# A change to a kernel

A Trainium2 kernel in raw Bass. Each change is traced through the code before it is run; then its result is given, and at the end why.

## The inputs

From the reference program:

~~~python
D_MODEL = 1024
BATCH = 1
SEQ = 1024
DEPTH = 2
DEC_BATCH = 8
DEC_SEQ = 1
PAST_LEN = 512
PAGE_SIZE = 128
N_A_LAYERS = DEPTH // 2
N_B_LAYERS = DEPTH - N_A_LAYERS
CHUNK = 128
CM_EXPAND = 2
CM_WIDTH = CM_EXPAND * D_MODEL
CM_GROUPS = 8
CM_GROUP_DIM = CM_WIDTH // CM_GROUPS
FA_HEAD_DIM = 64
FA_HEADS = D_MODEL // FA_HEAD_DIM
FA_WIDTH = FA_HEADS * FA_HEAD_DIM
Q_BLOCK = 128
DEEPNORM_ALPHA = (2.0 * DEPTH) ** 0.25
DEEPNORM_BETA = (8.0 * DEPTH) ** -0.25
FORGET_BIAS_INIT = 2.0
LN_EPS = 1e-5
kernel_name = 'hybrid_gmlp_fox_yoco_step'
~~~

The reference program's inputs, by name, type and shape:

~~~text
x_prompt: float32 [1, 1024, 1024]
x_sample: float32 [8, 1, 1024]
c_prompt: float32 [1, 1024]
c_sample: float32 [8, 1024]
cache_k: float32 [40, 128, 16, 64]
cache_v: float32 [40, 128, 16, 64]
cache_logf: float32 [40, 128, 16]
page_table: int32 [8, 4]
w_ada: float32 [2, 1024, 3072]
b_ada: float32 [2, 3072]
ln_g: float32 [2, 1024]
ln_b: float32 [2, 1024]
cm_w_in: float32 [1, 1024, 6144]
cm_b_in: float32 [1, 6144]
cm_ln_v_g: float32 [1, 2048]
cm_ln_v_b: float32 [1, 2048]
cm_w_s: float32 [1, 8, 128, 128]
cm_b_s: float32 [1, 8, 128]
cm_w_out: float32 [1, 2048, 1024]
cm_b_out: float32 [1, 1024]
kv_w: float32 [1024, 2064]
kv_b: float32 [2064]
fa_w_in: float32 [1, 1024, 2048]
fa_b_in: float32 [1, 2048]
fa_w_out: float32 [1, 1024, 1024]
fa_b_out: float32 [1, 1024]
~~~

## The kernel

This version passes the check below. Parts that the changes do not touch are left out, as marked.

~~~python
from contextlib import ExitStack
import concourse.bass as bass
from concourse import mybir
F32 = mybir.dt.float32
F32R = mybir.dt.float32r
BF16 = mybir.dt.bfloat16
I32 = mybir.dt.int32
ACT = mybir.ActivationFunctionType
ALU = mybir.AluOpType
AX = mybir.AxisListType
P = 128
D = 1024
KB = D // P
T = 1024
TT = T // P
NS = 8
TA = T + NS
TH = TA // 3
W = 2 * D
WB = W // P
H = 16
HD = 64
NP = 4
PAST = NP * P
HALF = 512
# ... lines 26 to 29 left out
U_V, U_ZU, U_OUT, U_F, U_B, U_FA = 0, WB, 3 * WB, 4 * WB, 4 * WB + 1, 4 * WB + 1 + 4 * KB
U_FS = U_FA + KB
N_UNITS = U_FS
COLS = {}
# ... lines 34 to 36 left out
    COLS[_name] = (_n, _k)
    _n += _k
N_COLS = _n
def wait(eng, sem, value):
    if isinstance(value, int) and value <= 0:
        return
    eng.wait_ge(sem, value)
def settle(eng, sem):
    eng.sem_inc(sem, 1)
def trunk(nc, units, w_ada, c_t, x_t, cols_d, ws_t, bs_row, ln_rows, table, cache_k, cache_v, cache_f,
          y_out, ys_out, k_out, v_out, f_out, kqv_s_out, vn_out):
    ctx = ExitStack()
    with ctx:
        sems = {}
        def S(name):
            if name not in sems:
                sems[name] = ctx.enter_context(nc.semaphore(name))
            return sems[name]
        BASE = 16512
        R1 = BASE
        R2 = R1 + 2 * KB * TA * 4
        RW = R2 + WB * TA * 4
        R3 = RW + 6 * 4096
        RC = R3 + 45216
        def at(name, shape, dt, offset):
            return nc.alloc_sbuf_tensor_at(name, shape, dt, offset=offset)
        const_end = [RC]
        def const(name, shape, dt=F32):
# ... lines 65 to 71 left out
        raw = at("raw", [P, 2, KB, P], F32, RW)
# ... lines 73 to 89 left out
        bs_b = at("bs_b", [P, KB, P], F32, R3 + 28736)
# ... lines 91 to 116 left out
        fp = at("fp", [H, TA], F32, R3)
        fe = at("fe", [H, TA], F32, R3 + 20480)
        f_ones = at("f_ones", [H, T], F32, R3 + 28672)
        fc = at("fc", [H, T], F32, R3 + 12288)
# ... lines 121 to 140 stand in the diff
        cols = const("cols", [P, N_COLS])
        ident = const("ident", [P, P])
        identb = const("identb", [P, P], BF16)
        ones = const("ones", [P, P])
# ... lines 145 to 151 left out
        sq = const("sq", [P, WB, NS])
        sgS = const("sgS", [P, WB, NS])
        rS = const("rS", [P, KB, NS])
        x1S = const("x1S", [P, KB, 9])
        hS = const("hS", [P, KB, 9])
        kqvzS = const("kqvzS", [P, 4, KB, 9])
# ... lines 158 to 163 left out
        hbz = const("hbz", [P, WB])
# ... lines 165 to 174 left out
        otmp = const("otmp", [P, HD])
        hbz2 = const("hbz2", [P, 1])
# ... lines 177 to 188 stand in the diff
            return cols[:, a:a + n] if i is None else cols[:, a + i:a + i + 1]
        def col_at(name, i):
            a, _ = COLS[name]
            return cols[:, bass.ds(a + i, 1)] if not isinstance(i, int) else col(name, i)
        def wide(ap, n):
            return ap.rearrange("p (a o) -> p a o", o=1).broadcast_to([ap.shape[0], ap.shape[1], n])
        def over(ap, n):
            return ap.rearrange("p (o b) -> p o b", o=1).broadcast_to([ap.shape[0], n, ap.shape[1]])
# ... lines 197 to 203 stand in the diff
            return bank(3 * s + t)[:, 0:TH]
        def thirds(eng_op, s, sb, *rest):
# ... lines 206 to 210 left out
        scr_q = nc.dram_tensor("scr_q", [NS, D], F32, kind="Internal").ap()
        block = ctx.enter_context(nc.Block())
        @block.sync
        def _(sp):
            sp.dma_start(cT[:, :, :], c_t).then_inc(S("c_in"), 16)
            sp.dma_start(cols[:, :], cols_d).then_inc(S("cols_in"), 16)
            for a in (8, 0):
                for i in range(4):
                    sp.dma_start(ada_first[:, a + 2 * i:a + 2 * i + 2, :, :],
                                 w_ada[a + 2 * i:a + 2 * i + 2, :, :, :].rearrange("u p k c -> p u k c"))\
# ... lines 221 to 227 stand in the diff
                sp.dma_start(raw[:, slot, :, :], units[u, :, :, :]).then_inc(S(f"raw_in{slot}"), 16)
            load(0, 0)
            load(1, 1)
            with sp.Fori(0, WB // 2 - 1) as i:
# ... lines 232 to 256 left out
            def load_b(m, s):
                wait(sp, S("mm"), 3 * m - 5)
# ... lines 259 to 267 left out
            for b in range(KB):
                if b == 0:
                    sp.wait_ge(S("mm"), 12 * KB - 5)
                if b == 1:
                    sp.wait_ge(S("mm"), 12 * KB - 2)
                load(U_FA + b, (U_FA + b) % 2)
                if b == 0:
                    sp.wait_ge(S("v_hl"), KB)
                    sp.wait_ge(S("pv_done"), 16 * KB)
                if b >= 2:
                    sp.wait_ge(S("r2_ready"), 2 * b - 2)
                sp.wait_ge(S("scr_x_out0"), 16 * TT // 2)
                sp.wait_ge(S("scr_x_out1"), 16 * TT // 2)
                sp.dma_start(xb2[:, b % 2, :], scr_x[b, :, :]).then_inc(S(f"xb2_in{b % 2}"), 16)
# ... lines 282 to 300 stand in the diff
            sp.wait_ge(S("y_out0"), 16 * TT // 2)
            sp.wait_ge(S("y_out1"), 16 * TT // 2)
            sp.wait_ge(S("ys_ready"), 1)
            sp.dma_start(ys_out, rS[:, :, :]).then_inc(S("ys_out"), 16)
            sp.wait_ge(S("ys_out"), 16)
        @block.gpsimd
        def _(pool):
            g = nc.gpsimd
            g.memset(ident[:, :], 1.0).then_inc(S("pc"), 1)
            g.memset(ones[:, :], 1.0).then_inc(S("pc"), 1)
# ... lines 311 to 313 left out
            g.memset(maskp[:, :], 1.0).then_inc(S("pc"), 1)
# ... lines 315 to 320 left out
            g.affine_select(out=mask8[:, :, :], in_=mask8[:, :, :], compare_op=ALU.is_equal, fill=0.0, base=0,
                            pattern=[[1, NS], [0, H]], channel_multiplier=-1).then_inc(S("consts"), 1)
            g.affine_select(out=maskp[:, :], in_=maskp[:, :], compare_op=ALU.is_ge, fill=0.0, base=0,
                            pattern=[[-H, NS]], channel_multiplier=1).then_inc(S("pc"), 1)
# ... lines 325 to 331 stand in the diff
                wait(pool, S("spatial_done"), j - 1)
                pool.wait_ge(S("v_norm"), 1)
                g.tensor_tensor(vcur[:, s, :, :], V[:, j, :, :], wide(vr[:, :], P), ALU.mult).then_inc(S("vcur_mul"), 1)
                pool.wait_ge(S("vcur_mul"), j + 1)
                g.tensor_tensor(vcur[:, s, :, :], vcur[:, s, :, :], wide(vnm[:, :], P), ALU.add)\
# ... lines 337 to 358 left out
            def store_kv(j, par):
                pool.wait_ge(S("evac"), 12 * j + 3)
                wait(pool, S("k_out"), 16 * j)
# ... lines 362 to 364 left out
                pool.dma_start(k_out[j, :, :], kf[:, :]).then_inc(S("k_out"), 16)
                pool.wait_ge(S("evac"), 12 * j + 9)
                settle(pool, S("settled"))
                pool.dma_start(v_out[j, :, :], vT[:, :]).then_inc(S("v_out"), 16)
# ... lines 369 to 378 left out
            with pool.Fori(0, KB // 2 - 1) as i2:
                phase(2 * i2 + 1, 1)
                phase(2 * i2 + 2, 0)
# ... lines 382 to 409 stand in the diff
        def _(act):
            A = nc.scalar.activation
            def hi(u, slot, n, free="hl_used", value=None):
                act.wait_ge(S(f"raw_in{slot}"), 16 * n)
                wait(act, S(free), u - 1 if value is None else value)
                A(w_hi[:, slot, :, :], raw[:, slot, :, :], ACT.Copy).then_inc(S("hi_ready"), 1)
            def hi_scaled(u, slot, n, free, value):
                act.wait_ge(S(f"raw_in{slot}"), 16 * n)
# ... lines 418 to 489 left out
            def layer_norm_act(t, n0, dst, free):
                act.wait_ge(S("ln_var"), n0 + t + 1)
                A(lr[:, t % 2:t % 2 + 1], lr[:, t % 2:t % 2 + 1], ACT.Sqrt).then_inc(S("ln_sqrt"), 1)
                act.wait_ge(S("ln_stat"), n0 + t + 1)
                wait(act, S(free), t - 1)
                A(dst, pair(t % 2), ACT.Identity, bias=lnm[:, t % 2:t % 2 + 1], scale=lr[:, t % 2:t % 2 + 1])\
                    .then_inc(S("ln_hat"), 1)
# ... lines 497 to 517 left out
            def evac_hi(j, q, half, par):
                act.wait_ge(S("mm"), 12 * j + 3 * q + half + 2)
                src = bank((q + half + 1) % 2)
# ... lines 521 to 551 left out
            def o_part(j, i):
                act.wait_ge(S("pv_done"), 16 * j + i + 1)
                act.wait_ge(S("rcp_ready"), 16 * j + i + 1)
                wait(act, S("o_evac"), 16 * j + i)
# ... lines 556 to 593 left out
            for b in range(KB):
                if b + 1 < KB:
                    u = U_FA + b + 1
# ... lines 597 to 604 stand in the diff
                        .then_inc(S("fg2_ready"), 1)
# ... lines 606 to 617 stand in the diff
            chain = [0]
            def link(ins):
                chain[0] += 1
                ins.then_inc(S("dve_chain"), 1)
                dve.wait_ge(S("dve_chain"), chain[0])
            def lo(u, slot):
                dve.wait_ge(S("hi_ready"), u + 1)
                v.tensor_tensor(w_lo[:, slot, :, :], raw[:, slot, :, :], w_hi[:, slot, :, :].bitcast(F32), ALU.subtract)\
                    .then_inc(S("lo_ready"), 1)
            def lo_scaled(u, slot):
                dve.wait_ge(S("hi_ready"), u + 1)
                for k in range(KB):
                    last = v.scalar_tensor_tensor(w_lo[:, slot, k, :], raw[:, slot, k, :], one_p[:, k:k + 1],
                                                  w_hi[:, slot, k, :].bitcast(F32), ALU.mult, ALU.subtract)
                last.then_inc(S("lo_ready"), 1)
            dve.wait_ge(S("c_in"), 16)
            dve.wait_ge(S("thc"), 1)
# ... lines 635 to 642 stand in the diff
            link(v.tensor_scalar(one_p[:, :], mT[:, 8:16, 8], 1.0, None, ALU.add))
            dve.wait_ge(S("x_in"), 16)
# ... lines 645 to 660 left out
                    h_low(k - 1)
# ... lines 662 to 668 stand in the diff
                                              bs_b[:, g, :], ALU.mult, ALU.add)
            last.then_inc(S("cst_ready"), 1)
            def store_v(j, s):
# ... lines 672 to 674 left out
                v.tensor_copy(V[:, j, :, :], pair(3).rearrange("p (t c) -> p t c", c=P)).then_inc(S("v_stored"), 1)
# ... lines 676 to 694 left out
            def sample_norm(n, x, nb, gname, g0, bname, out):
                link(v.tensor_reduce(red[:, :], x.rearrange("p b n -> p n b"), AX.X, ALU.add))
                v.tensor_scalar(red[:, :], red[:, :], 1.0 / (nb * P), None, ALU.mult).then_inc(S("s_sum"), 1)
                dve.wait_ge(S("s_mm"), 2 * n - 1)
                link(v.tensor_copy(mean[:, :], bank(SUMS[n])[:, 0:NS]))
                link(v.tensor_tensor(out, x, over(mean[:, :], nb), ALU.subtract))
                link(v.tensor_tensor(sq[:, 0:nb, :], out, out, ALU.mult))
                link(v.tensor_reduce(red[:, :], sq[:, 0:nb, :].rearrange("p b n -> p n b"), AX.X, ALU.add))
                v.tensor_scalar(red[:, :], red[:, :], 1.0 / (nb * P), None, ALU.mult).then_inc(S("s_sum"), 1)
                dve.wait_ge(S("s_mm"), 2 * n)
                v.tensor_scalar(rsd[:, :], bank(SUMS[n])[:, 0:NS], EPS, None, ALU.add).then_inc(S("s_var"), 1)
                dve.wait_ge(S("s_sqrt"), n)
                link(v.reciprocal(rsd[:, :], rsd[:, :]))
                link(v.tensor_tensor(out, out, over(rsd[:, :], nb), ALU.mult))
                a, b = COLS[gname][0] + g0, COLS[bname][0] + g0
                link(v.tensor_tensor(out, out, wide(cols[:, a:a + nb], NS), ALU.mult))
                return v.tensor_tensor(out, out, wide(cols[:, b:b + nb], NS), ALU.add)
            link(sample_norm(1, vS[:, :, :], WB, "v_g", 0, "v_b", vnS[:, :, :]))
            link(v.tensor_tensor(sgS[:, :, :], vnS[:, :, :], wide(col("w_s00"), NS), ALU.mult))
            v.tensor_tensor(sgS[:, :, :], sgS[:, :, :], wide(col("b_s0"), NS), ALU.add).then_inc(S("vn_s"), 1)
# ... lines 715 to 720 left out
                    last = v.scalar_tensor_tensor(tmp0[:, t * TH:(t + 1) * TH], third(0, t), col_at("b_in", 2 * WB + j),
                                                  tmp0[:, t * TH:(t + 1) * TH], ALU.add, ALU.mult)
# ... lines 723 to 774 left out
            def residual_s(x):
                link(v.tensor_tensor(rS[:, :, :], rS[:, :, :], gS[:, :, :], ALU.mult))
                link(v.scalar_tensor_tensor(rS[:, :, :], x, ALPHA, rS[:, :, :], ALU.mult, ALU.add))
# ... lines 778 to 841 left out
            def evac_s(j, q):
                dve.wait_ge(S("mm"), 12 * j + 3 * q + 1)
                v.tensor_scalar(kqvzS[:, q, j, :], bank(q % 2)[:, 0:9], col_at("b_kqvz", q * KB + j), None, ALU.add)\
                    .then_inc(S("evac"), 1)
                if q == 3:
                    dve.wait_ge(S("evac"), 12 * j + 3 * q + 1)
                    wait(dve, S("ev_hi"), 6 * j)
                    v.tensor_scalar(hbz2[:, :], kqvzS[:, 3, j, 8:9], 0.5, None, ALU.mult).then_inc(S("hbz_ready"), 1)
            EV = {0: 0, 1: 2, 3: 4}
            def evac_lo(j, q, half, par):
                src = bank((q + half + 1) % 2)
                cs = slice(half * HALF, half * HALF + HALF)
                if q == 2:
                    dve.wait_ge(S("mm"), 12 * j + 3 * q + half + 2)
                    wait(dve, S("v_out"), 16 * j)
                    wait(dve, S("vt_done"), j)
                    v.tensor_scalar(vT[:, cs], src, col_at("b_kqvz", 2 * KB + j), None, ALU.add).then_inc(S("evac"), 1)
                    return
                dve.wait_ge(S("ev_hi"), 6 * j + EV[q] + half + 1)
                if q == 0:
                    v.scalar_tensor_tensor(kq_lo[:, par, 0, cs], src, col_at("b_kqvz", j),
                                           kq_hi[:, par, 0, cs].bitcast(F32), ALU.add, ALU.subtract).then_inc(S("evac"), 1)
                elif q == 1:
                    v.scalar_tensor_tensor(kq_lo[:, par, 1, cs], src, kqvzS[:, 1, j, 8:9],
                                           kq_hi[:, par, 1, cs].bitcast(F32), ALU.add, ALU.subtract).then_inc(S("evac"), 1)
                else:
                    wait(dve, S("zs_done"), 2 * j + half)
# ... lines 869 to 871 left out
                    v.tensor_scalar(zb[:, :], src, kqvzS[:, 3, j, 8:9], 0.5, ALU.add, ALU.mult).then_inc(S("evac"), 1)
                    dve.wait_ge(S("evac"), 12 * j + 3 * q + half + 2)
                    v.scalar_tensor_tensor(y2T[:, j, cs], zth[:, :], 1.0, zb[:, :], ALU.add, ALU.mult)\
                        .then_inc(S("zs_done"), 1)
            def v_lo(j):
# ... lines 877 to 882 stand in the diff
                if i < 2:
                    dve.wait_ge(S(f"ckb_in{i}"), 16 * j + 16)
                wait(dve, S("t_done"), 16 * j + i)
                settle(dve, S("settled"))
                v.tensor_tensor_reduce(out=prob[:, 0:nk * P], in0=pair(1)[:, 0:nk * P], in1=ckb[:, i % 2, 0:nk * P],
# ... lines 888 to 897 left out
            def o_full(j, i):
# ... lines 899 to 901 left out
                v.scalar_tensor_tensor(otok[:, i // 2, (i % 2) * HD:(i % 2 + 1) * HD], bank(6 + i % 2)[:, 0:HD],
                                       rcp[:, i % 2:i % 2 + 1], otmp[:, :], ALU.mult, ALU.add).then_inc(S("o_evac"), 1)
            def gate_o(j):
                dve.wait_ge(S("ot_done"), j + 1)
                dve.wait_ge(S("zs_done"), 2 * j + 2)
                v.tensor_tensor(y2T[:, j, :], pair(1), y2T[:, j, :], ALU.mult).then_inc(S("y2_ready"), 1)
# ... lines 908 to 914 left out
            def phase(j, par, more):
                for i in range(16):
# ... lines 917 to 921 left out
                    if more and i in HALVES:
                        evac_lo(j + 1, *HALVES[i], 1 - par)
                    if more and i in (5, 10):
                        evac_s(j + 1, i // 5)
                    if more and i in (0, 5, 10):
# ... lines 927 to 932 stand in the diff
                    evac_s(j + 1, 3)
# ... lines 934 to 937 left out
                if more:
                    evac_lo(j + 1, 3, 1, 1 - par)
            phase(0, 0, True)
            with dve.Fori(0, KB // 2 - 1) as i2:
                phase(2 * i2 + 1, 1, True)
# ... lines 943 to 952 stand in the diff
                for half in range(2):
                    n = 2 * b + half
                    dve.wait_ge(S("fg2_ready"), n + 1)
                    if half == 0:
# ... lines 957 to 989 stand in the diff
            v.scalar_tensor_tensor(Ld[:, PAST:PAST + 1], dn[:, 2:3], SCALE, cd[:, PAST:PAST + 1], ALU.mult, ALU.subtract)
            link(v.scalar_tensor_tensor(Ld[:, 0:PAST], bank(5), SCALE, cd[:, 0:PAST], ALU.mult, ALU.subtract))
            v.tensor_reduce(dn[:, 0:1], Ld[:, :], AX.X, ALU.max, negate=True).then_inc(S("d_max"), 1)
            dve.wait_ge(S("d_exp"), 1)
            link(v.reciprocal(dn[:, 1:2], dn[:, 1:2]))
# ... lines 995 to 1014 stand in the diff
                v.tensor_tensor(xh2[:, t % 2, :], xh2[:, t % 2, :], g_row[:, :], ALU.mult).then_inc(S("ln2_mul"), 1)
# ... lines 1016 to 1018 left out
                v.tensor_tensor(yo[:, t % 2, :], xh2[:, t % 2, :], b_row[:, :], ALU.add).then_inc(S("yo_ready"), 1)
            for t in range(TT):
                layer_norm_stats(t, TT)
# ... lines 1022 to 1027 stand in the diff
            def three(out, lhs_hi, lhs_lo, rhs_hi, rhs_lo, first, last):
                mm(out, lhs_lo, rhs_hi, start=first, stop=False)
                mm(out, lhs_hi, rhs_lo, start=False, stop=False)
                return mm(out, lhs_hi, rhs_hi, start=False, stop=last)
# ... lines 1032 to 1043 left out
            def block_a(u, slot, s, k0=0, rhs=(h_hi, h_lo), nk=KB, waits=None):
                pe.wait_ge(S("lo_ready"), u + 1)
# ... lines 1046 to 1073 left out
            def sample_sums(n):
                for i in range(2):
                    pe.wait_ge(S("s_sum"), 2 * n - 1 + i)
                    mm(bank(SUMS[n])[:, 0:NS], ones[:, :], red[:, :], start=True, stop=True).then_inc(S("s_mm"), 1)
# ... lines 1078 to 1121 left out
            def ln_forward(t, src, n0):
                wait(pe, S("ln_hat"), n0 + t - 1)
                for k in range(KB):
                    last = nc.tensor.transpose(pair(t % 2)[:, k * P:(k + 1) * P], src[:, k, t * P:(t + 1) * P], ident[:, :])
                last.then_inc(S("ln_tr"), 1)
# ... lines 1127 to 1140 left out
            def sample_cols(out, slot, src):
                for k in range(KB):
                    last = mm(out, raw[:, slot, k, :], src[:, k, :], start=(k == 0), stop=(k == KB - 1))
                return last
# ... lines 1145 to 1148 left out
            pe.wait_ge(S("lo_ready"), U_F + 1)
# ... lines 1150 to 1155 left out
            sample_cols(bank(2)[:, 0:9], 0, x1S).then_inc(S("f_mm"), 1)
            def step(j, q, n):
                slot = (U_B + q) % 2
                half, k = divmod(n, KB)
                if n == 0:
                    wait(pe, S("evac"), 12 * j + 3 * q - 1)
                    pe.wait_ge(S("lo_ready"), U_B + 4 * j + q + 1)
                    last = sample_cols(bank(q % 2)[:, 0:9], slot, hS if q in (1, 3) else x1S)
                    last.then_inc(S("mm"), 1)
                if k == 0:
                    wait(pe, S("evac"), 12 * j + 3 * q + half)
                last = token_step(bank((q + half + 1) % 2), slot, half, k)
                if k == KB - 1:
                    last.then_inc(S("mm"), 1)
            def transpose_vt(j):
                pe.wait_ge(S("evac"), 12 * j + 9)
# ... lines 1172 to 1175 left out
            def scores(j, i, par):
# ... lines 1177 to 1180 left out
                if i == 0:
                    pe.wait_ge(S("evac"), 12 * j + 6)
                    wait(pe, S("y2_ready"), j)
                wait(pe, S("nl_ready"), 16 * j + i)
                for c in range((nk + 3) // 4):
# ... lines 1186 to 1189 left out
                    mm(out, kq_lo[rows, par, 1, qs], kq_hi[rows, par, 0, ks], start=True, stop=False)
                    mm(out, kq_hi[rows, par, 1, qs], kq_lo[rows, par, 0, ks], start=False, stop=False)
# ... lines 1192 to 1197 stand in the diff
                wait(pe, S("pt_ready"), 16 * j + i)
                if i == 0:
                    pe.wait_ge(S("v_hl"), j + 1)
                for k in range(nk):
                    last = nc.tensor.transpose(pair(2)[:, k * P:(k + 1) * P], prob[:, k * P:(k + 1) * P], ident[:, :])
                last.then_inc(S("t_done"), 1)
            def values(j, i):
# ... lines 1205 to 1207 left out
                wait(pe, S("o_evac"), 16 * j + max(i - 1, 0))
# ... lines 1209 to 1213 left out
                last.then_inc(S("pv_done"), 1)
# ... lines 1215 to 1220 left out
            def phase(j, par, more):
                for i in range(16):
# ... lines 1223 to 1225 left out
                    if more:
                        for n in range(3 * i, 3 * i + 3):
# ... lines 1228 to 1233 stand in the diff
                            step(j + 1, 3, n)
                transpose_p(j, 15)
# ... lines 1236 to 1241 left out
                pe.wait_ge(S("o_evac"), 16 * j + 16)
# ... lines 1243 to 1251 left out
            for b in range(KB):
                slot = (U_FA + b) % 2
                pe.wait_ge(S("lo_ready"), U_FA + b + 1)
                for half in range(2):
                    cs = slice(half * HALF, half * HALF + HALF)
                    if b == 0:
                        pe.wait_ge(S("evac"), 12 * KB)
                    wait(pe, S("fg2_ready"), 2 * b + half - 1)
                    for k in range(KB):
                        if b == 0 and half == 0:
                            pe.wait_ge(S("y2_split"), k + 1)
# ... lines 1263 to 1314 stand in the diff
    from concourse.bass_utils import run_bass_kernel_spmd as run
    x = {k: np.asarray(a) for k, a in inputs.items()}
    def blocks(w):
        k, n = w.shape
# ... lines 1319 to 1325 left out
    units = np.concatenate([
# ... lines 1327 to 1343 left out
    cols = np.concatenate([
# ... lines 1345 to 1378 left out
~~~

## The check

Each version is built for the chip and then run in the instruction-level simulator with its race detector on. The run must end, and the outputs must be finite and agree with the reference within bounds. A version can fail by a data race, a semaphore race, a deadlock, NaN or inf, wrong values, a read of memory that it has not written, or a refusal by the build. The simulator fills memory that was never written with NaN and refuses most reads of bytes that still belong to an earlier tile.

## Change 1, to the kernel above

~~~diff
--- before.py
+++ after.py
@@ -121,20 +121,27 @@
         y2_hi = at("y2_hi", [P, KB, T], F32R, R1 + 32768)
         y2_lo = at("y2_lo", [P, KB, T], F32R, R2 + 32768)
         r2T = at("r2T", [P, KB, T], F32, R1)
-        pages = at("pages", [P, 2, NP, D], F32, R2)
+        pages = at("pages", [P, 4, NP, D], F32, R2)
+        qtok1 = at("qtok1", [NS, D], F32, R2 + 32768)
         xb2 = at("xb2", [P, 2, T], F32, R3)
         g_row = at("g_row", [P, D], F32, R3)
         b_row = at("b_row", [P, D], F32, R3 + 4096)
-        fg2 = at("fg2", [P, 2, HALF], F32, R3 + 8192)
-        xh2 = at("xh2", [P, 2, D], F32, R3 + 12288)
-        qtok = at("qtok", [NS, D], F32, R3 + 12288)
-        ktok = at("ktok", [NS, D], F32, R3 + 16384)
-        yo = at("yo", [P, 2, D], F32, R3 + 20480)
-        qb = at("qb", [P, D], F32, R3 + 28672)
+        fg2 = at("fg2", [P, 2, HALF], F32, R3 + 20480)
+        PZ = at("PZ", [P, NP, NS, P], F32, R1 + 32768)
+        xh2 = at("xh2", [P, 2, D], F32, R1 + 49152)
+        yo = at("yo", [P, 2, D], F32, R1 + 57344)
+        qbs = [at("qb0", [P, D], F32, R3 + 16384), at("qb1", [P, D], F32, R3 + 8192)]
+        qtok = at("qtok", [NS, D], F32, R3 + 24576)
+        omask = at("omask", [P, D], F32, R3 + 24576)
+        ktok = at("ktok", [NS, D], F32, R3 + 28672)
         vtok = at("vtok", [NS, D], F32, R3 + 32768)
-        scol = at("scol", [P, NP, NS, H], F32, R3 + 36864)
-        pTd = at("pTd", [P, NP, P], F32, R3 + 36864)
-        fpg = at("fpg", [P, NP, NS, H], F32, R3 + 38912)
+        qk_new = at("qk_new", [NS, D], F32, R3 + 40960)
+        scol = at("scol", [P, NP, NS, H], F32, R3 + 12288)
+        fpg = at("fpg", [P, NP, NS, H], F32, R3 + 14336)
+        fsw = at("fsw", [P, 6, KB, P], F32, RW)
+        fsw6 = at("fsw6", [P, KB, P], F32, R3 + 16384)
+        fsw7 = at("fsw7", [P, KB, P], F32, R3 + 8192)
+        fsws = [fsw[:, i, :, :] for i in range(6)] + [fsw6[:, :, :], fsw7[:, :, :]]
         cd = at("cd", [P, PAST + 1], F32, R3 + 40960)
         Ld = at("Ld", [P, PAST + 1], F32, R3 + 43040)
         assert 43040 + 2052 <= 45216
@@ -177,12 +184,13 @@
         fS = const("fS", [H, NS])
         mask8 = const("mask8", [NS, NS, H])
         maskp = const("maskp", [P, NS])
-        ex = at("ex", [NS, 2, NS, H], F32, R3 + 24576)
-        sn = at("sn", [NS, 2, H], F32, R3 + 26112)
-        pd = at("pd", [NS, P], F32, R3 + 25600)
-        pdx = at("pdx", [P, NS], F32, R3 + 26240)
+        ex = at("ex", [NS, 2, NS, H], F32, R3 + 38912)
+        sn = at("sn", [NS, 2, H], F32, R3 + 40448)
+        pd = at("pd", [NS, P], F32, R3 + 39936)
+        pdx = at("pdx", [P, NS], F32, R3 + 40576)
+        hm = at("hm", [P, H], F32, R3 + 40864)
         dn = const("dn", [P, 4])
-        oS = at("oS", [P, KB, NS], F32, R3 + 26368)
+        oS = at("oS", [P, KB, NS], F32, R3 + 40608)
         ptab = const("ptab", [1, NS * NP], I32)
         def col(name, i=None):
             a, n = COLS[name]
@@ -197,7 +205,7 @@
         ps = [ctx.enter_context(nc.psum_tensor(f"bank{i}{i + 1}", [P, 2, 512], F32)) for i in (0, 2, 4, 6)]
         def bank(b):
             return ps[b // 2][:, b % 2, :]
-        SUMS = {1: 3, 2: 7, 3: 7}
+        SUMS = {1: 3, 2: 7, 3: 4}
         def pair(n):
             return ps[n][:, :, :].rearrange("p a b -> p (a b)")
         def third(s, t):
@@ -221,7 +229,7 @@
                       .then_inc(S(f"ada_in{(a + 2 * i) // 4}"), 16)
             sp.dma_start(xT[:, :, :], x_t).then_inc(S("x_in"), 16)
             sp.dma_start(wsT[:, :, :], ws_t).then_inc(S("ws_in"), 16)
-            sp.dma_start(bs_b[:, :, :], bs_row.broadcast_to([P, KB, P])).then_inc(S("bs_in"), 16)
+            sp.dma_start(bs_b[:, :, :], bs_row.broadcast_to([P, KB, P])).then_inc(S("ws_in"), 16)
             sp.dma_start(ptab[:, :], table).then_inc(S("table_in"), 16)
             def load(u, slot, i=None):
                 wait(sp, S("lo_ready"), u - 1)
@@ -282,19 +290,11 @@
             sp.wait_ge(S("r2_ready"), 2 * KB)
             sp.dma_start(g_row[:, :], ln_rows[0:1, :].broadcast_to([P, D])).then_inc(S("rows_in"), 16)
             sp.dma_start(b_row[:, :], ln_rows[1:2, :].broadcast_to([P, D])).then_inc(S("rows_in"), 16)
-            sp.wait_ge(S("tok_ready"), 1)
-            sp.dma_start(scr_q, qtok[:, :]).then_inc(S("scr_q"), 16)
-            sp.wait_ge(S("scr_q"), 16)
-            for b in range(NS):
-                if b == 0:
-                    sp.wait_ge(S("pv_done"), 16 * KB)
-                wait(sp, S("qk_prod"), b)
-                sp.dma_start(qb[:, :], scr_q[b:b + 1, :].broadcast_to([P, D])).then_inc(S("qb_in"), 16)
+            sp.wait_ge(S("lo_ready"), U_FS)
+            sp.wait_ge(S("fa_mm"), 2 * KB)
+            sp.wait_ge(S("pages_used"), NS)
             for b in range(KB):
-                u = U_FS + b
-                wait(sp, S("lo_ready"), U_FS)
-                wait(sp, S("fs_used"), b - 1)
-                sp.dma_start(raw[:, u % 2, :, :], units[U_FA + b, :, :, :]).then_inc(S(f"raw_in{u % 2}"), 16)
+                sp.dma_start(fsws[b], units[U_FA + b, :, :, :]).then_inc(S("fsw_in"), 16)
             for t in range(TT):
                 sp.wait_ge(S("yo_ready"), t + 1)
                 sp.dma_start(y_out[t * P:(t + 1) * P, :], yo[:, t % 2, :]).then_inc(S(f"y_out{t % 2}"), 16)
@@ -325,7 +325,7 @@
             pool.wait_ge(S("pc"), 7)
             g.affine_select(out=maskp[:, :], in_=maskp[:, :], compare_op=ALU.is_ge, fill=0.0, base=H - 1,
                             pattern=[[H, NS]], channel_multiplier=-1).then_inc(S("consts"), 1)
-            pool.wait_ge(S("ws_in"), 16)
+            pool.wait_ge(S("ws_in"), 32)
             g.affine_select(out=wsT[:, :, :], in_=wsT[:, :, :], compare_op=ALU.is_ge, fill=0.0, base=0,
                             pattern=[[0, KB], [1, P]], channel_multiplier=-1).then_inc(S("ws_ready"), 1)
             def norm_v(j, s):
@@ -382,28 +382,49 @@
             pool.wait_ge(S("evac"), 12 * KB)
             pool.dma_start(kqv_s_out, kqvzS[:, 0:3, :, :]).then_inc(S("kqv_s_out"), 16)
             pool.wait_ge(S("table_in"), 16)
-            pool.wait_ge(S("lo_ready"), U_B + 4 * KB)
             pool.wait_ge(S("mm"), 12 * KB)
-            pool.wait_ge(S("pv_done"), 16 * KB)
-            pool.wait_ge(S("o_evac"), 16 * KB)
-            with pool.Fori(0, NS) as b:
+            def load_set(cache, b, s):
+                for p in range(NP):
+                    page = pool.value_load(ptab[0:1, bass.ds(b * NP + p, 1)], min_val=0, max_val=cache_k.shape[0] - 1)
+                    pool.dma_start(pages[:, s, p, :], cache[bass.ds(page, 1), :, :].rearrange("a p c -> p (a c)"))\
+                        .then_inc(S(f"pages_in{s}"), 16)
+            def load_f(b):
                 for p in range(NP):
                     page = pool.value_load(ptab[0:1, bass.ds(b * NP + p, 1)], min_val=0, max_val=cache_f.shape[0] - 1)
                     pool.dma_start(fpg[:, p, b, :], cache_f[bass.ds(page, 1), :, :].rearrange("a p h -> p (a h)"))\
                         .then_inc(S("fpg_in"), 16)
-            def load_pages(cache, b, s, n):
-                wait(pool, S("pages_used"), n - 1)
-                for p in range(NP):
-                    page = pool.value_load(ptab[0:1, bass.ds(b * NP + p, 1)], min_val=0, max_val=cache_k.shape[0] - 1)
-                    pool.dma_start(pages[:, s, p, :], cache[bass.ds(page, 1), :, :].rearrange("a p c -> p (a c)"))\
-                        .then_inc(S(f"pages_in{s}"), 16)
-            for cache, n0 in ((cache_k, 0), (cache_v, NS)):
-                first = 2 if n0 == 0 else 0
-                for b in range(first):
-                    load_pages(cache, b, b % 2, n0 + b)
-                with pool.Fori(first // 2, NS // 2) as i:
-                    for s in range(2):
-                        load_pages(cache, 2 * i + s, s, n0 + 2 * i + s)
+            def load_q(b, s):
+                wait(pool, S("qk_prod"), NP * (b - 1))
+                settle(pool, S("settled"))
+                row = scr_q[b:b + 1, :] if isinstance(b, int) else scr_q[bass.ds(b, 1), :]
+                pool.dma_start(qbs[s][:, :], row.broadcast_to([P, D])).then_inc(S(f"qb_in{s}"), 16)
+            load_set(cache_k, 0, 0)
+            load_set(cache_k, 1, 1)
+            pool.wait_ge(S("tok_ready"), 1)
+            pool.dma_start(scr_q, qtok1[:, :]).then_inc(S("scr_q"), 16)
+            pool.wait_ge(S("scr_q"), 16)
+            pool.wait_ge(S("zs_done"), 2 * KB)
+            pool.wait_ge(S("v_out"), 16 * KB)
+            pool.wait_ge(S("k_out"), 16 * KB)
+            load_q(0, 0)
+            load_q(1, 1)
+            load_f(0)
+            load_f(1)
+            with pool.Fori(1, NS // 2) as i:
+                for s in range(2):
+                    load_q(2 * i + s, s)
+                    pool.wait_ge(S("pages_used"), 2 * i + s - 1)
+                    load_set(cache_k, 2 * i + s, s)
+                    load_f(2 * i + s)
+            for b in range(NS):
+                if b < 2:
+                    pool.wait_ge(S("pages_used"), NS - 1 + b)
+                elif b == 2:
+                    pool.wait_ge(S("fa_mm"), 2 * KB)
+                    g.memset(PZ[:, :, :, :], 0.0).then_inc(S("pz_zero"), 1)
+                elif b >= 4:
+                    pool.wait_ge(S("pages_used"), NS + b - 3)
+                load_set(cache_v, b, b % 4)
             for name, n in (("vn_out", 16), ("k_out", 16 * KB), ("v_out", 16 * KB), ("kqv_s_out", 16)):
                 pool.wait_ge(S(name), n)
         @block.scalar
@@ -597,8 +618,6 @@
                     hi(u, u % 2, u // 2 + 1, *(("fa_mm", 2 * b) if b else ("mm", 12 * KB)))
                 for half in range(2):
                     n = 2 * b + half
-                    if n == 0:
-                        act.wait_ge(S("v_out"), 16 * KB)
                     act.wait_ge(S("fa_mm"), n + 1)
                     wait(act, S("r2_ready"), n - 1)
                     A(fg2[:, half, :], bank(half), ACT.Identity, bias=gb[:, b:b + 1], scale=g1[:, b:b + 1])\
@@ -606,12 +625,9 @@
             act.wait_ge(S("d_max"), 1)
             A(Ld[:, :], Ld[:, :], ACT.Exp, bias=dn[:, 0:1], accum_out=dn[:, 1:2]).then_inc(S("d_exp"), 1)
             A(sq[:, 0:KB, :], kqvzS[:, 3, :, 0:NS], ACT.Tanh, scale=0.5).then_inc(S("zs_th"), 1)
+            for t in range(TT):
+                layer_norm_act(t, TT, xh2[:, t % 2, :], "yo_ready")
             sqrt_s(3)
-            for t in range(TT):
-                if t == 0:
-                    act.wait_ge(S("sn_ready"), 1)
-                    act.wait_ge(S("scr_q"), 16)
-                layer_norm_act(t, TT, xh2[:, t % 2, :], "yo_ready")
         @block.vector
         def _(dve):
             v = nc.vector
@@ -635,8 +651,7 @@
             link(v.scalar_tensor_tensor(scT[:, :, :], thc[:, :, :], 1.0, cT[:, :, :], ALU.add, ALU.mult))
             v.tensor_scalar(scT[:, :, :], scT[:, :, :], 0.5, None, ALU.mult).then_inc(S("sc_ready"), 1)
             dve.wait_ge(S("cols_in"), 16)
-            v.tensor_scalar(hbz[:, :], cols[:, COLS["b_in"][0] + 2 * WB:COLS["b_in"][0] + 3 * WB], 0.5, None, ALU.mult)\
-                .then_inc(S("hbz"), 1)
+            v.tensor_scalar(hbz[:, :], cols[:, COLS["b_in"][0] + 2 * WB:COLS["b_in"][0] + 3 * WB], 0.5, None, ALU.mult)
             dve.wait_ge(S("ada0_mm"), 1)
             link(v.tensor_tensor(mT[:, 0:16, :], bank(0)[:, 0:16 * 9].rearrange("p (a n) -> p a n", n=9),
                                  wide(cols[:, 0:16], 9), ALU.add))
@@ -662,7 +677,7 @@
             h_low(KB - 1)
             lo(1, 1)
             dve.wait_ge(S("rs_mm"), 1)
-            dve.wait_ge(S("bs_in"), 16)
+            dve.wait_ge(S("ws_in"), 32)
             for j in range(WB):
                 g = j // 2
                 last = v.scalar_tensor_tensor(Cst[:, j, :], pair(3)[:, g * P:(g + 1) * P], col("v_b", j),
@@ -877,6 +892,23 @@
                 dve.wait_ge(S("v_hi"), j + 1)
                 v.tensor_tensor(Vhl[:, :, :, 1, :], pair(2).rearrange("p (t h d) -> p t h d", t=TT, h=2),
                                 Vhl[:, :, :, 0, :].bitcast(F32), ALU.subtract).then_inc(S("v_hl"), 1)
+            def tok(n, dst, src):
+                dve.wait_ge(S("tok_mm"), n)
+                v.tensor_copy(dst[:, :], pair(src)[0:NS, :]).then_inc(S("tok_ready"), 1)
+            def score(n):
+                b, p = divmod(n, NP)
+                if n == 0:
+                    dve.wait_ge(S("k_out"), 16 * KB)
+                if p == 0:
+                    dve.wait_ge(S(f"pages_in{b % 2}"), 16 * NP * (b // 2 + 1))
+                    dve.wait_ge(S(f"qb_in{b % 2}"), 16 * (b // 2 + 1))
+                v.tensor_tensor(pages[:, b % 2, p, :], pages[:, b % 2, p, :], qbs[b % 2][:, :], ALU.mult)\
+                    .then_inc(S("qk_prod"), 1)
+                dve.wait_ge(S("qk_prod"), n + 1)
+                last = v.tensor_reduce(scol[:, p, b, :], pages[:, b % 2, p, :].rearrange("p (h d) -> p h d", d=HD), AX.X, ALU.add)
+                if p == NP - 1:
+                    last.then_inc(S("pages_used"), 1)
+            EARLY = 13
             def logits(j, i):
                 nk = i // 2 + 1
                 dve.wait_ge(S("s_done"), 16 * j + i + 1)
@@ -927,6 +959,10 @@
                         split_lo(j + 1, i // 5 + 1)
                     if i >= 1:
                         o_full(j, i - 1)
+                    if not more and i == 1:
+                        tok(1, qtok1, 0)
+                    if not more and i >= 16 - EARLY:
+                        score(i - 16 + EARLY)
                 pt_low(j, 15)
                 o_full(j, 15)
                 if more:
@@ -943,10 +979,12 @@
                 phase(2 * i2 + 2, 0, True)
             phase(KB - 1, 1, False)
             gates(1, "fa_b_out")
+            dve.wait_ge(S("scr_q"), 16)
             for k in range(KB):
                 dve.wait_ge(S("y2_hi"), k + 1)
                 v.tensor_tensor(y2_lo[:, k, :], y2T[:, k, :], y2_hi[:, k, :].bitcast(F32), ALU.subtract)\
                     .then_inc(S("y2_split"), 1)
+            taken = EARLY
             for b in range(KB):
                 if b + 1 < KB:
                     lo(U_FA + b + 1, (U_FA + b + 1) % 2)
@@ -957,33 +995,27 @@
                         dve.wait_ge(S(f"xb2_in{b % 2}"), 16 * (b // 2 + 1))
                     v.scalar_tensor_tensor(r2T[:, b, half * HALF:(half + 1) * HALF], xb2[:, b % 2, half * HALF:(half + 1) * HALF],
                                            ALPHA, fg2[:, half, :], ALU.mult, ALU.add).then_inc(S("r2_ready"), 1)
-            dve.wait_ge(S("k_out"), 16 * KB)
-            for n, (q, dst) in enumerate(((1, qtok), (0, ktok), (2, vtok))):
-                dve.wait_ge(S("tok_mm"), n + 1)
-                v.tensor_copy(dst[:, :], pair(n % 2 + 2)[0:NS, :]).then_inc(S("tok_ready"), 1)
-            dve.wait_ge(S("tok_ready"), 3)
-            link(v.tensor_tensor(yo[0:NS, 0, :], qtok[:, :], ktok[:, :], ALU.mult))
-            link(v.tensor_reduce(sn[:, 0, :], yo[0:NS, 0, :].rearrange("p (h d) -> p h d", d=HD), AX.X, ALU.add))
-            dve.wait_ge(S("fs_mm"), 1)
-            link(v.tensor_copy(sn[:, 1, :], bank(2)[0:NS, 0:H]))
+                    for m in range(1 + (n % 2 == 1 and n < 6)):
+                        score(taken)
+                        taken += 1
+                    if n == 12:
+                        tok(2, qtok, 2)
+                        tok(3, ktok, 3)
+                    if n == 14:
+                        tok(4, vtok, 2)
+            assert taken == NS * NP
+            dve.wait_ge(S("tok_ready"), 4)
+            link(v.tensor_tensor(qk_new[:, :], qtok[:, :], ktok[:, :], ALU.mult))
+            link(v.tensor_reduce(sn[:, 0, :], qk_new[:, :].rearrange("p (h d) -> p h d", d=HD), AX.X, ALU.add))
+            dve.wait_ge(S("tok_mm"), 5)
+            link(v.tensor_copy(sn[:, 1, :], bank(6)[0:NS, 0:H]))
             for c in range(2):
                 last = v.tensor_tensor(ex[:, c, :, :], over(sn[:, c, :], NS), mask8[:, :, :], ALU.mult)
             last.then_inc(S("sn_ready"), 1)
-            for b in range(NS):
-                s = b % 2
-                dve.wait_ge(S(f"pages_in{s}"), 16 * NP * (b // 2 + 1))
-                dve.wait_ge(S("qb_in"), 16 * (b + 1))
-                for p in range(NP):
-                    last = v.tensor_tensor(pages[:, s, p, :], pages[:, s, p, :], qb[:, :], ALU.mult)
-                last.then_inc(S("qk_prod"), 1)
-                dve.wait_ge(S("qk_prod"), b + 1)
-                for p in range(NP):
-                    last = v.tensor_reduce(scol[:, p, b, :], pages[:, s, p, :].rearrange("p (h d) -> p h d", d=HD), AX.X, ALU.add)
-                last.then_inc(S("pages_used"), 1)
             dve.wait_ge(S("d_tr"), 1)
             v.tensor_copy(Ld[:, 0:PAST], bank(4))
             dve.wait_ge(S("d_new"), 1)
-            link(v.tensor_copy(dn[:, 2:4], bank(3)[:, 0:2]))
+            link(v.tensor_copy(dn[:, 2:4], bank(6)[:, 0:2]))
             link(v.tensor_copy(Ld[:, PAST:PAST + 1], dn[:, 3:4]))
             link(v.tensor_tensor_scan(cd[:, :], ones[:, 0:1].broadcast_to([P, PAST + 1]), Ld[:, :], 0.0, ALU.mult, ALU.add))
             dve.wait_ge(S("d_tr"), 2)
@@ -995,20 +1027,13 @@
             link(v.tensor_scalar(Ld[:, :], Ld[:, :], dn[:, 1:2], None, ALU.mult))
             v.tensor_scalar(pdx[:, :], maskp[:, :], Ld[:, PAST:PAST + 1], None, ALU.mult).then_inc(S("d_p"), 1)
             dve.wait_ge(S("d_tr"), 3)
-            v.tensor_copy(pTd[:, :, :], bank(4).rearrange("p (a b) -> p a b", b=P))
+            dve.wait_ge(S("pz_zero"), 1)
+            for b in range(NS):
+                v.tensor_copy(PZ[:, :, b, b * H:(b + 1) * H], bank(4).rearrange("p (a b) -> p a b", b=P)[:, :, b * H:(b + 1) * H])
             v.tensor_copy(pd[:, :], bank(5)[0:NS, 0:P]).then_inc(S("d_pt"), 1)
-            dve.wait_ge(S("pages_used"), 2 * NS)
-            o4 = bank(6)[:, 0:2 * KB * NS].rearrange("p (b c e) -> p c b e", b=NS, c=KB)
+            link(v.tensor_reduce(hm[:, :], ident[:, :].rearrange("p (b h) -> p h b", h=H), AX.X, ALU.add))
             dve.wait_ge(S("zs_th"), 1)
-            for e in range(2):
-                v.tensor_copy(oS[e * HD:(e + 1) * HD, :, :], o4[e * HD:(e + 1) * HD, :, :, e])
             link(v.scalar_tensor_tensor(sq[:, 0:KB, :], sq[:, 0:KB, :], 1.0, kqvzS[:, 3, :, 0:NS], ALU.add, ALU.mult))
-            v.scalar_tensor_tensor(oS[:, :, :], oS[:, :, :], 0.5, sq[:, 0:KB, :], ALU.mult, ALU.mult).then_inc(S("os_ready"), 1)
-            dve.wait_ge(S("fs_used"), KB)
-            link(v.tensor_tensor(rS[:, :, :], bank(7)[:, 0:KB * NS].rearrange("p (a b) -> p a b", b=NS),
-                                 wide(col("fa_b_out"), NS), ALU.add))
-            residual_s(x1S[:, :, 0:NS])
-            sample_norm(3, rS[:, :, :], KB, "ln_g", KB, "ln_b", rS[:, :, :]).then_inc(S("ys_ready"), 1)
             dve.wait_ge(S("rows_in"), 32)
             def finish(t):
                 dve.wait_ge(S("ln_hat"), TT + t + 1)
@@ -1022,6 +1047,18 @@
                 if t >= 1:
                     finish(t - 1)
             finish(TT - 1)
+            dve.wait_ge(S("pages_used"), 2 * NS)
+            dve.wait_ge(S("d_pv"), 1)
+            v.tensor_tensor(omask[:, :].rearrange("p (h d) -> p h d", d=HD), pair(3).rearrange("p (h d) -> p h d", d=HD),
+                            wide(hm[:, :], HD), ALU.mult).then_inc(S("om_ready"), 1)
+            dve.wait_ge(S("d_o"), 1)
+            v.scalar_tensor_tensor(oS[:, :, :], bank(4)[:, 0:KB * NS].rearrange("p (a b) -> p a b", b=NS), 0.5,
+                                   sq[:, 0:KB, :], ALU.mult, ALU.mult).then_inc(S("os_ready"), 1)
+            dve.wait_ge(S("fs_used"), 1)
+            link(v.tensor_tensor(rS[:, :, :], bank(5)[:, 0:KB * NS].rearrange("p (a b) -> p a b", b=NS),
+                                 wide(col("fa_b_out"), NS), ALU.add))
+            residual_s(x1S[:, :, 0:NS])
+            sample_norm(3, rS[:, :, :], KB, "ln_g", KB, "ln_b", rS[:, :, :]).then_inc(S("ys_ready"), 1)
         @block.tensor
         def _(pe):
             mm = nc.tensor.matmul
@@ -1192,6 +1229,10 @@
                     mm(out, kq_hi[rows, par, 1, qs], kq_hi[rows, par, 0, ks], start=False, stop=not end)
                 mm(pair(1)[:, qt * P:(qt + 1) * P], identb[:, :], maskb[:, :], start=False, stop=True)\
                     .then_inc(S("s_done"), 1)
+            def turn(q, n):
+                for c in range(KB):
+                    last = mm(pair(n)[0:NS, c * P:(c + 1) * P], kqvzS[:, q, c, 0:NS], ident[:, :], start=True, stop=True)
+                last.then_inc(S("tok_mm"), 1)
             def transpose_p(j, i):
                 nk = i // 2 + 1
                 pe.wait_ge(S("p_ready"), 16 * j + i + 1)
@@ -1228,6 +1269,9 @@
                             step(j + 1, n // 16, n % 16)
                     if i >= 1:
                         values(j, i - 1)
+                    if not more and i == 0:
+                        pe.wait_ge(S("evac"), 12 * KB)
+                        turn(1, 0)
                 def z_steps(a, b):
                     for n in range(a, b):
                         if more:
@@ -1263,52 +1307,60 @@
                         last = three(bank(half), w_hi[:, slot, k, :], w_lo[:, slot, k, :],
                                      y2_hi[:, k, cs], y2_lo[:, k, cs], k == 0, k == KB - 1)
                     last.then_inc(S("fa_mm"), 1)
-            for n, q in enumerate((1, 0, 2)):
-                wait(pe, S("tok_ready"), n - 1)
-                for c in range(KB):
-                    last = mm(pair(n % 2 + 2)[0:NS, c * P:(c + 1) * P], kqvzS[:, q, c, 0:NS], ident[:, :],
-                              start=True, stop=True)
-                last.then_inc(S("tok_mm"), 1)
-            mm(bank(2)[0:NS, 0:H], fS[:, :], ident[0:H, 0:H], start=True, stop=True).then_inc(S("fs_mm"), 1)
-            pe.wait_ge(S("tok_ready"), 3)
+                if b == 4:
+                    turn(1, 2)
+                    turn(0, 3)
+                if b == 5:
+                    pe.wait_ge(S("tok_ready"), 3)
+                    turn(2, 2)
+                    mm(bank(6)[0:NS, 0:H], fS[:, :], ident[0:H, 0:H], start=True, stop=True).then_inc(S("tok_mm"), 1)
+            pe.wait_ge(S("tok_ready"), 4)
             pe.wait_ge(S("fpg_in"), 16 * NP * NS)
             for p in range(NP):
                 last = nc.tensor.transpose(bank(4)[:, p * P:(p + 1) * P], fpg[:, p, :, :].rearrange("p b h -> p (b h)"), ident[:, :])
             last.then_inc(S("d_tr"), 1)
-            pe.wait_ge(S("sn_ready"), 1)
-            for c in range(2):
-                last = mm(bank(3)[:, c:c + 1], ex[:, c, :, :].rearrange("p b h -> p (b h)"), ones[0:NS, 0:1],
-                          start=True, stop=True)
-            last.then_inc(S("d_new"), 1)
             pe.wait_ge(S("pages_used"), NS)
             for p in range(NP):
                 last = nc.tensor.transpose(bank(5)[:, p * P:(p + 1) * P], scol[:, p, :, :].rearrange("p b h -> p (b h)"), ident[:, :])
             last.then_inc(S("d_tr"), 1)
+            pe.wait_ge(S("sn_ready"), 1)
+            for c in range(2):
+                last = mm(bank(6)[:, c:c + 1], ex[:, c, :, :].rearrange("p b h -> p (b h)"), ones[0:NS, 0:1],
+                          start=True, stop=True)
+            last.then_inc(S("d_new"), 1)
+            pe.wait_ge(S("r2_ready"), 2 * KB)
+            pe.wait_ge(S("fg2_ready"), 2 * KB)
+            ln_forward(0, r2T, TT)
+            ln_forward(1, r2T, TT)
             pe.wait_ge(S("d_p"), 1)
             for p in range(NP):
                 nc.tensor.transpose(bank(4)[:, p * P:(p + 1) * P], Ld[:, p * P:(p + 1) * P], ident[:, :])
             mm(bank(5)[0:NS, 0:P], pdx[:, :], ident[:, :], start=True, stop=True).then_inc(S("d_tr"), 1)
             pe.wait_ge(S("d_pt"), 1)
             for b in range(NS):
-                s = b % 2
-                pe.wait_ge(S(f"pages_in{s}"), 16 * NP * (NS // 2 + b // 2 + 1))
-                for c in range(KB):
-                    out = bank(6)[:, (b * KB + c) * 2:(b * KB + c) * 2 + 2]
-                    hc = b * H + 2 * c
-                    for p in range(NP):
-                        mm(out, pages[:, s, p, c * P:(c + 1) * P], pTd[:, p, hc:hc + 2], start=(p == 0), stop=False)
-                    last = mm(out, vtok[:, c * P:(c + 1) * P], pd[:, hc:hc + 2], start=False, stop=True)
+                s = b % 4
+                pe.wait_ge(S(f"pages_in{s}"), 16 * NP * (b // 4 + (5 if s < 2 else 1)))
+                for p in range(NP):
+                    for h in range(2):
+                        last = mm(bank(6 + h), PZ[:, p, b, :], pages[:, s, p, h * 512:(h + 1) * 512],
+                                  start=(b == 0 and p == 0), stop=False)
                 last.then_inc(S("pages_used"), 1)
+                if b + 2 < TT:
+                    ln_forward(b + 2, r2T, TT)
+            for h in range(2):
+                last = mm(bank(6 + h), pd[:, :], vtok[:, h * 512:(h + 1) * 512], start=False, stop=True)
+            last.then_inc(S("d_pv"), 1)
+            pe.wait_ge(S("om_ready"), 1)
+            for c in range(KB):
+                last = mm(bank(4)[:, c * NS:(c + 1) * NS], omask[:, c * P:(c + 1) * P], maskp[:, :], start=True, stop=True)
+            last.then_inc(S("d_o"), 1)
             pe.wait_ge(S("os_ready"), 1)
+            pe.wait_ge(S("fsw_in"), 16 * KB)
             for b in range(KB):
-                u = U_FS + b
-                pe.wait_ge(S(f"raw_in{u % 2}"), 16 * (u // 2 + 1))
-                sample_cols(bank(7)[:, b * NS:(b + 1) * NS], u % 2, oS).then_inc(S("fs_used"), 1)
+                for k in range(KB):
+                    last = mm(bank(5)[:, b * NS:(b + 1) * NS], fsws[b][:, k, :], oS[:, k, :], start=(k == 0), stop=(k == KB - 1))
+            last.then_inc(S("fs_used"), 1)
             sample_sums(3)
-            pe.wait_ge(S("r2_ready"), 2 * KB)
-            pe.wait_ge(S("fg2_ready"), 2 * KB)
-            for t in range(TT):
-                ln_forward(t, r2T, TT)
 def kernel(**inputs):
     import numpy as np
     import concourse.bacc as bacc
~~~

### Trace

1. The hunks in order.
   - Tiles: `pages` grows to 4 slots in R2. `qtok1` is new at R2+32768. `fg2`, `qbs`, `qtok`, `ktok`, `scol`, `fpg`, `ex`, `sn`, `pd`, `pdx`, `oS`, `omask`, `hm`, `qk_new`, `fsw*` are placed in R3 or RW; `PZ`, `xh2`, `yo` go over the upper half of R1.
   - `SUMS[3]` becomes bank 4. `bs_in` merges into `ws_in` (16 to 32).
   - SP drops the `scr_q` and `qb` traffic and loads eight `fsws` on `fsw_in`.
   - Pool loads K pages and `qbs` early, then V pages in four slots, and clears `PZ`.
   - ACT drops a `v_out` wait and moves `sqrt_s(3)` after the layer norms.
   - DVE drops the `hbz` increment, adds `tok` and `score` to the last phase and the FA loop, and moves the sample tail to the end.
   - PE adds `turn` in the last phase and after FA blocks 4 and 5, and rewrites the values step with `PZ`.

2. Space. `pages` is 4·4·1024·4 = 65536 bytes per partition against R2's 16·1032·4 = 66048. In R1, `PZ` takes 32768..49152, `xh2` ends at 57344 and `yo` at 65536, inside 66048. In R3 the small tiles run `ex` 38912..39936, `pd` ..40448, `sn` ..40576, `pdx` ..40608, `oS` ..40864, `hm` ..40928, then `cd` from 40960. They are disjoint. `qk_new` covers `cd` and `Ld`, but its two DVE uses are linked and come before `Ld` is first written. `fsw` is exactly 24576 bytes, the size of RW.

3. Is `ws_in` sound with two DMAs? Both printed waits use 32, the full sum, so a partial count cannot satisfy either. Any further waits on `ws_in` or `hbz` are in lines left out.

4. `qtok1`, first trip. In the last phase PE at i=0 does `pe.wait_ge(S("evac"), 12 * KB)`, then `turn(1, 0)` writes banks 0 and 1. DVE at i=1 waits for `tok_mm` 1, copies, and brings `tok_ready` to 1. Pool then stores `qtok1` to `scr_q`. Could `y2_lo`, on the same bytes, overwrite it before the DMA has read it? `dve.wait_ge(S("scr_q"), 16)` stands before the split loop. Banks 0 and 1 are next written by FA block 0, which waits for `y2_split` 1; that comes later on DVE's FIFO than the copy.

5. Early scores. `score(0)` runs at i=3 and needs `k_out` 128, `pages_in0` 64 and `qb_in0` 16. Pool issues both page sets after `mm` 96, then waits for `tok_ready` 1, `zs_done`, `v_out` and `k_out`; none of these needs a score. Trip b=2 on Pool waits for `qk_prod` 4 and `pages_used` 1, reached at score 3. `score(12)` (b=3, p=0) needs `pages_in1` 128, and Pool's b=3 needs `pages_used` 2, reached at score 7. What the overwritten bytes of R2 and R3 held during the phase is in lines left out.

6. Score count. EARLY is 13. The FA loop adds one for each of 16 values of n, plus one more for n = 1, 3, 5: 19. The total 32 equals `NS * NP`, so the assertion holds.

7. FA loop handshakes, by hand. For each n = 2b+half, PE runs one half and increments `fa_mm`. ACT does `act.wait_ge(S("fa_mm"), n + 1)`, writes `fg2` and increments `fg2_ready`. DVE does `dve.wait_ge(S("fg2_ready"), n + 1)` and then makes r2.
   - n=0: `fa_mm` 1, `fg2_ready` 1, DVE proceeds.
   - Block 4 (n=8, 9): `fa_mm` reaches 10. PE then issues `turn(1, 2)` and `turn(0, 3)`, taking `tok_mm` to 2 and 3 with no wait.
   - Block 5 (n=10, 11): PE's waits need `fg2_ready` 9 and 10, both available. `fa_mm` reaches 12.

8. After block 5 PE reaches `pe.wait_ge(S("tok_ready"), 3)` inside `if b == 5:`, before block 6. Who raises `tok_ready` to 3? Only `tok` increments it. The first call gave 1. The next two are `tok(2, qtok, 2)` and `tok(3, ktok, 3)` under DVE's `if n == 12:`. That is b=6, half=0, and lies below the wait at the top of the same half trip, `fg2_ready` ≥ 13.

9. Can `fg2_ready` reach 13 first? Its thirteenth increment is ACT's n=12, behind `fa_mm` ≥ 13. The thirteenth `fa_mm` is PE's block 6, half 0, which follows PE's blocked wait in program order. So PE waits for DVE's `tok(3)`, DVE for ACT's n=12, and ACT for PE's block 6. The values freeze at `tok_ready` 1, `fa_mm` 12, `fg2_ready` 12.

10. Indentation check: `if b == 5:` is at the level of `for half`, in the body of `for b`, so it runs before block 6. `if n == 12:` is in the half loop, after the `r2_ready` instruction. Both loops are Python-unrolled in-order streams, and each wait sits in its own engine's stream, so no reordering moves block 6 ahead. The old code made its three token turns after the whole FA loop, without such a cycle.

11. Remaining places, briefly.
   - `pages_used` is raised by DVE to 8 and then by PE, which waits for 8 first, so no increments mix.
   - `fsw6` and `fsw7` cover `qbs`, and SP waits for `pages_used` 8 before loading them.
   - `PZ` covers `y2_hi`, and Pool waits for `fa_mm` 16.
   - V slots 2 and 3 cover `y2_lo`; Pool passes the same `fa_mm` 16 wait at b=2.
   - Bank 6 and 7 accumulation starts once per bank, at b=0, p=0, and covers all 128 rows. The last `pd` matmul adds to it.
   - All of these V-side steps come after the blocked point.

12. Weighing: the three-engine cycle at FA block 5/6 is certain on every schedule and precedes the new tail. No earlier fault follows from the printed lines; hidden overlaps of early loads remain possible but unsupported. The forecast is that PE, ACT and DVE stop for ever with `tok_ready` at 1.

Verdict before the run: it deadlocks (chance of passing: 3 in 100).

### Result

The version deadlocked.

~~~text
DeadlockException: Deadlock detected!
simulate(): machine quiescent with 40 timeline(s) still parked — deadlock:
  Core 0: PE waits for DVE, DVE waits for ACT, ACT waits for PE.
  The program has branches, so an instruction said to be still to come may never run.
  Core 0: PE is stuck at I-11414 (Matmult, kernel.py:1234): tok_ready (Sem162) is 1 and must be >= 3. DVE I-5455 (TensorCopy, kernel.py:897) would add 1, but c
~~~

## Trying a fix

Step 9 found this cycle: PE's stuck Matmult is `turn(2, 2)`'s first, behind `tok_ready` >= 3; the value 1 is `tok(1)`'s, and DVE's TensorCopy is `tok`'s copy. The text breaks off after "but c". Running that turn after block 6 supplies `fa_mm` 13 first.

~~~diff
--- before.py
+++ after.py
@@ -1311,5 +1311,5 @@
                     turn(1, 2)
                     turn(0, 3)
-                if b == 5:
+                if b == 6:
                     pe.wait_ge(S("tok_ready"), 3)
                     turn(2, 2)
~~~

Block 6 half 0 now brings `fa_mm` to 13, so ACT and DVE pass n=12 and `tok_ready` reaches 3. The turn brings `tok_mm` to 4 before block 7, and `tok(4)` at n=14 follows that block's first half, so no new cycle appears. Banks 4 to 7 stay guarded by the same wait. The unrun tail and the early loads over hidden tiles remain the main risk. Chance of passing: 85 in 100.

The patched version passed the check.

The run confirms that the three engines get past blocks 5 and 6 and that the rest agrees with the reference in the simulator; the patched version was not run on a chip. The patch cures the fault and keeps the early turns. It gives up one block of lead for `turn(2, 2)` and the `fS` product. Moving DVE's copies to `n == 11` would also break the cycle, by the code.

## Why change 1 failed

The rule comes from the code and the message: each wait must be met by an increment that does not depend on what follows the wait. Before the change DVE's copies, like PE's turns, stood after the FA loop, and each copy waited for its own turn; of the turns only the third waited for a copy, the first, so no wait led back to itself. A chip would hang too (not run): the Trainium skill's hang page gives unsatisfiable semaphore waits as a cause.

The trace in hindsight. The forecast of a deadlock was right, and by the reported cause. Steps 8 and 9 decided it. Recounted, the frozen values stand: `tok_ready` 1 as printed, `fa_mm` 12 and `fg2_ready` 12 by the code. Step 6's 13 + 19 = 32 holds too. Steps 3 and 5 left open other waits on `ws_in` or `hbz` and the earlier use of bytes in R2 and R3, both in left-out lines. The patched version keeps those lines, so its pass in the simulator settles both for the check. Step 12 named hidden overlaps as possible; the same pass closes that, again for the check. The trace named no second fault, and the run of the patched version showed none.

To carry over. When work is moved within the streams of several engines, take each wait that is new, or whose own place or increment has moved, at its exact trip if it is in a loop, and follow the increment that meets it back through every engine's stream, checking that none of that path lies behind the wait itself.
